# A change to a kernel

A Trainium2 kernel in Tile. Each change is traced through the code before it is run; then its result is given, and at the end why.

## The inputs

From the reference program:

~~~python
D_MODEL = 1024
BATCH = 1
SEQ = 512
DEPTH = 2
GRID_W = 64
N_MIXERS = 2
NA_HEADS = 16
NA_HEAD_DIM = D_MODEL // NA_HEADS
NA_ROWS_MAX = 8
NA_KW = 16
NA_QB = 16
NA_KC = NA_QB + NA_KW
NEG_INF = -1e30
RW_HEAD = 64
RW_HEADS = D_MODEL // RW_HEAD
RW_DECAY_LORA = max(32, int(round(1.8 * D_MODEL ** 0.5 / 32)) * 32)
RW_ICLR_LORA = max(32, int(round(1.8 * D_MODEL ** 0.5 / 32)) * 32)
RW_GATE_LORA = max(32, int(round(0.6 * D_MODEL ** 0.8 / 32)) * 32)
RW_GN_EPS = 64e-5
D_FF = 2816
LN_EPS = 1e-5
DN_ALPHA = (2 * DEPTH) ** 0.25
DN_BETA = (8 * DEPTH) ** -0.25
kernel_name = "hybrid_natten_rwkv7_macaron_deepnorm"
_drawn_inputs = setup_inputs
def setup_inputs(seed: int = 0) -> dict:
    key = jax.random.key(seed)
    ks = iter(jax.random.split(key, 32))
    D, F = D_MODEL, D_FF
    n_a = (DEPTH + 1) // 2
    n_b = DEPTH // 2
    nrm = lambda shape, s: jax.random.normal(next(ks), shape, jnp.float32) * s
    return {
        'x': nrm((BATCH, SEQ, D), 1.0),
        'ffn_w_in': nrm((DEPTH, 2, D, 2 * F), D ** -0.5),
        'ffn_w_out': nrm((DEPTH, 2, F, D), F ** -0.5 * DN_BETA),
        'ln_g': 1.0 + nrm((DEPTH, 3, D), 0.02),
        'ln_b': nrm((DEPTH, 3, D), 0.02),
        'na_w_qkv': nrm((n_a, D, 3 * D), D ** -0.5),
        'na_b_qkv': nrm((n_a, 3 * D), 0.02),
        'na_rpb': nrm((n_a, NA_HEADS, 2 * NA_ROWS_MAX - 1, 2 * NA_KW - 1), 0.02),
        'na_w_o': nrm((n_a, D, D), D ** -0.5 * DN_BETA),
        'na_b_o': nrm((n_a, D), 0.02),
        'rw_mix': jax.random.uniform(next(ks), (n_b, 6, D), jnp.float32),
        'rw_w_rkv': nrm((n_b, 3, D, D), D ** -0.5),
        'rw_w0': jax.random.uniform(next(ks), (n_b, 2, D), jnp.float32, -6.0, 0.0),
        'rw_w1': nrm((n_b, 2, D, RW_DECAY_LORA), D ** -0.5),
        'rw_w2': nrm((n_b, 2, RW_DECAY_LORA, D), 0.5 * RW_DECAY_LORA ** -0.5),
        'rw_a0': nrm((n_b, 2, D), 0.1),
        'rw_a1': nrm((n_b, 2, D, RW_ICLR_LORA), D ** -0.5),
        'rw_a2': nrm((n_b, 2, RW_ICLR_LORA, D), 0.5 * RW_ICLR_LORA ** -0.5),
        'rw_g1': nrm((n_b, D, RW_GATE_LORA), D ** -0.5),
        'rw_g2': nrm((n_b, RW_GATE_LORA, D), RW_GATE_LORA ** -0.5),
        'rw_k_k': 0.85 + nrm((n_b, D), 0.02),
        'rw_k_a': 1.0 + nrm((n_b, D), 0.02),
        'rw_r_k': nrm((n_b, RW_HEADS, RW_HEAD), 0.1),
        'rw_lnx_g': 1.0 + nrm((n_b, D), 0.02),
        'rw_lnx_b': nrm((n_b, D), 0.02),
        'rw_w_out': nrm((n_b, D, D), D ** -0.5 * DN_BETA),
    }
def setup_inputs(seed=0):
    import zlib
    import numpy as np
    out = dict(_drawn_inputs(seed))
    spreads = {}
    factors = {'na_b_qkv': 6.971,
     'na_rpb': 33.338,
     'na_b_o': 3.519,
     'rw_w1': 8.0,
     'rw_w2': 8.0,
     'rw_a0': 7.185,
     'rw_k_k': 64.0,
     'rw_k_a': 8.0,
     'rw_lnx_g': 28.653,
     'rw_lnx_b': 27.211}
    for name, (base, spread) in spreads.items():
        noise = np.random.default_rng([zlib.crc32(name.encode()), seed]).standard_normal(out[name].shape)
        drawn = base * np.exp(spread * noise) if base else spread * noise
        out[name] = __import__('jax').numpy.asarray(drawn.astype(out[name].dtype))
    for name, factor in factors.items():
        out[name] = (out[name] * factor).astype(out[name].dtype)
    return out
~~~

## The kernel

This version passes the check below. Parts that the changes do not touch are left out, as marked.

~~~python
import math
from contextlib import ExitStack, contextmanager
import numpy as np
import concourse.bass as bass
import concourse.tile as tile
from concourse import mybir
from concourse.masks import make_identity
F32 = mybir.dt.float32
BF16 = mybir.dt.bfloat16
F32R = mybir.dt.float32r
I32 = mybir.dt.int32
AF = mybir.ActivationFunctionType
ALU = mybir.AluOpType
AX = mybir.AxisListType
P = 128
D = 1024
S = 512
FF = 2816
NF = FF // P
ND = D // P
NT = S // P
ROWS = 8
GW = 64
QB = 16
KW = 16
NB = GW // QB
HEADS = 16
HD = 64
ALPHA = 4 ** 0.25
LN_EPS = 1e-5
NEG = -1e30
C_LNG, C_LNB, C_BQ, C_BK = 0, 6, 12, 13
C_MIX, C_A0, C_KK, C_KA, C_RK, C_XG, C_XB = 14, 20, 22, 23, 24, 25, 26
C_A0H, C_NKK, C_KKH, C_KA1, C_KA2 = 27, 29, 30, 31, 32
NCOLS, NCOLS_ALL = 27, 33
CH = 64
NC = S // CH
NU = 2 * NC
RING = 11
LEAD = 4
NBUF = 10
MANUAL = {mybir.EngineType.PE}
# ... lines 43 to 48 stand in the diff
HALF = (A, B)
def chunks(ap):
    return ap.rearrange("p (c t) -> p c t", t=CH)
def halves_of(ap):
    return ap.rearrange("p (h t) -> p h t", h=2)
def flat2(ap):
    return ap[:, :D], ap[:, D:]
def flat(ap):
    return ap.rearrange("p a b -> p (a b)")
class Trunk:
    def __init__(self, ctx, tc):
        self.tc = tc
        self.nc = tc.nc
        nc = self.nc
        self.const = ctx.enter_context(tc.tile_pool(name="const", bufs=1))
        self.ident = self.const.tile([P, P], F32, name="ident")
        make_identity(nc, self.ident)
        self.eps = self.const.tile([P, 1], F32, name="eps")
        nc.gpsimd.memset(self.eps, LN_EPS)
    @contextmanager
    def activations(self):
        with self.pool("sb") as self.sb:
            yield
    def ring(self, dtype=F32R):
        return self.sb.tile([P, 2 * D], dtype, name="ring", tag="ring", bufs=RING)
    def new_xT(self):
        return XT([self.sb.tile([P, 4 * D], F32R, name="xT", tag="xT", bufs=2) for _ in range(2)])
    def load_x(self, src):
        self.x = [self.sb.tile([P, D], F32, name=f"x{t}", tag="x", bufs=NT) for t in range(NT)]
        for t in range(NT):
            self.nc.sync.dma_start(self.x[t], src(t))
    def store_x(self, dst):
        for t in range(NT):
            self.nc.sync.dma_start(dst(t), self.x[t])
    def load_cols_params(self, cols):
        nc = self.nc
        self.cols = self.const.tile([P, NCOLS_ALL, ND], F32, name="cols")
        nc.sync.dma_start(self.cols[:, :NCOLS, :], cols)
        for dst, src, n, mul, add in ((C_A0H, C_A0, 2, 0.5, 0.0), (C_NKK, C_KK, 1, -1.0, 0.0), (C_KKH, C_KK, 1, 0.5, 0.0),
                                      (C_KA1, C_KA, 1, 0.5, 0.0), (C_KA2, C_KA, 1, -0.5, 1.0)):
            nc.vector.tensor_scalar(self.cols[:, dst : dst + n, :], self.cols[:, src : src + n, :], mul, add, ALU.mult, ALU.add)
    def col(self, i, c):
        return self.cols[:, i, c : c + 1]
    @contextmanager
    def psum(self, **banks):
        with self.tc.tile_pool(name="ps", bufs=1, space=bass.MemoryType.PSUM) as self.ps:
            self.banks = banks
            yield
    @contextmanager
    def weights(self, n, raw=2):
        with self.pool("w") as self.sb_w:
            self.nw, self.nraw = n, raw
            yield
    def pool(self, name):
# ... lines 103 to 116 stand in the diff
    def rsqrt(self, out, v, t, scale, eps):
        nc = self.nc
        nc.vector.tensor_scalar(v, v, scale, eps, ALU.mult, ALU.add)
        nc.vector.tensor_scalar(out.bitcast(I32), v.bitcast(I32), -0.5, 1597463007.0, ALU.mult, ALU.add)
        for _ in range(3):
            nc.vector.scalar_tensor_tensor(t, out, -0.5, out, ALU.mult, ALU.mult)
            nc.vector.tensor_tensor(t, t, v, ALU.mult)
            nc.vector.scalar_tensor_tensor(out, t, 1.5, out, ALU.add, ALU.mult)
    def tmp(self):
        return self.sb.tile([P, S], F32, name="tmp", tag="tmp", bufs=4)
    def load_cols(self, w, c0, ring=False):
        return self.load_unit(w[:, c0 : c0 + P].rearrange("(c p) f -> p c f", p=P), ND, ring)
    def load_rows(self, w, r0, c0=0, ring=False):
        return self.load_unit(w[r0 : r0 + P, c0 : c0 + D], None, ring)
    def split(self, h, l, raw, eng=None):
        self.nc.scalar.activation(h, raw, AF.Copy)
        (eng or self.nc.vector).tensor_tensor(l, raw, h.bitcast(F32), ALU.subtract)
# ... lines 134 to 138 left out
    def proj(self, u, pp, xT, half=None):
        for c in range(ND):
            cs = slice(c * P, (c + 1) * P)
            out = halves_of(pp) if half is None else halves_of(pp)[:, half]
            self.mm3(out, u[:, 0, cs], u[:, 1, cs], *xT.get(c, half), c == 0, c == ND - 1)
        return pp
    def proj_cols(self, u, xT):
        return self.proj(u, self.bank(), xT)
    def lead(self, cols, xT):
        us = [self.load_cols(w, c0, True) for w, c0 in cols]
        self.led = us, [self.bank() for _ in us], xT
        for i in range(2):
            for u, pp in list(zip(*self.led[:2]))[i * LEAD // 2 : (i + 1) * LEAD // 2]:
                self.proj(u, pp, xT, 0)
            yield
    def follow(self):
        us, pps, xT = self.led
# ... lines 156 to 158 left out
    def acc_rows(self, acc, u, lhs, ts, first, last):
        nc = self.nc
        for t in ts:
            ah, al = lhs(t)
# ... lines 163 to 166 left out
    def token_major(self, load, lhs, n, done, lag=LEAD, lead=None):
        acc = {(t, h): self.bank() for t in range(NT) for h in range(2)}
        units = {}
# ... lines 170 to 178 left out
        parts = self.lead(*lead) if lead else None
# ... lines 180 to 187 left out
    def ln_params(self, i):
        return (self.bcast(self.ln_g[i // 3, i % 3], self.sb, "gbc"),
                self.bcast(self.ln_b[i // 3, i % 3], self.sb, "bbc"))
# ... lines 191 to 196 left out
    def residual_norm(self, params, xT, scale=ALPHA):
        nc = self.nc
        gbc, bbc = params
        banks = []
        def done(t, acc):
            y = self.x[t]
            if xT is not None and not banks:
                banks.extend((self.bank(), self.bank()) for _ in range(NT))
            s0, s1, mu, va, rs = self.small("st", 5)
            hs = [slice(h * 512, (h + 1) * 512) for h in range(2)]
            for h, sm in zip(range(2), (s0, s1)):
                nc.vector.scalar_tensor_tensor(y[:, hs[h]], y[:, hs[h]], scale, acc[h], ALU.mult, ALU.add, accum_out=sm)
            nc.vector.tensor_scalar(mu, s0, s1, -1.0 / D, ALU.add, ALU.mult)
            nc.scalar.activation(self.tmp().bitcast(BF16), y, AF.Square, bias=mu, accum_out=va)
            nc.scalar.activation(rs, va, AF.Sqrt, scale=1.0 / D, bias=self.eps)
            yn = [self.tmp() for _ in range(2)]
            for h in range(2):
                nc.vector.scalar_tensor_tensor(yn[h], y[:, hs[h]], mu, gbc[:, hs[h]], ALU.add, ALU.mult)
            nc.vector.reciprocal(rs, rs)
            for h in range(2):
                nc.vector.scalar_tensor_tensor(y[:, hs[h]], yn[h], rs, bbc[:, hs[h]], ALU.mult, ALU.add)
            if xT is not None:
                self.to_channels(t, y, xT, banks[t])
        return done
# ... lines 221 to 224 left out
    def ffn_lead(w_in):
        return [(w_in, FF * i + f * P) for f in range(LEAD // 2) for i in range(2)]
    def ffn(self, xT, w_in, w_out, ln, nxt, lead=None):
        nc = self.nc
        a = [self.ring().rearrange("p (i c s) -> p i c s", i=2, c=2) for _ in range(NF // 2)]
        for f in range(NF):
# ... lines 231 to 238 left out
            raw = self.tmp()
            nc.vector.scalar_tensor_tensor(raw, pu, 0.5, s, ALU.mult, ALU.mult)
            self.split(h, l, raw)
        params = self.ln_params(ln)
        nxt = nxt()
# ... lines 244 to 251 left out
    def attention(self, xT, w_qkv, b_qkv, bias, mask, w_o, b_o, ln, lead):
        nc = self.nc
        pairs = HEADS // 2
        with self.pool("na") as pool:
# ... lines 256 to 266 left out
            def add_bias(t, acc):
                for h in range(2):
                    hs = slice(h * 512, (h + 1) * 512)
# ... lines 270 to 276 left out
            oT = XT([self.ring() for _ in range(4)])
            na.v = ((v[0], v[1]), (v2[0], v2[1]), (v2[1], v2[2]), (v[2], v[3]))
            for hp in range(-1, pairs + 1):
# ... lines 280 to 294 left out
                if hp == pairs // 2:
                    boc = self.raw()
                    nc.sync.dma_start(boc, b_o.rearrange("(o d) -> o d", o=1).broadcast_to([P, D]))
                    for x in self.x:
                        nc.vector.scalar_tensor_tensor(x, x, ALPHA, boc, ALU.mult, ALU.add)
            params = self.ln_params(ln)
            nxt = self.new_xT()
            self.token_major(
                lambda k, ring: self.load_rows(w_o, k * P, ring=ring),
                oT.tokens, ND,
                self.residual_norm(params, nxt, scale=1.0), lead=(lead, nxt))
        return nxt
    def rwkv_project(self, dram, xraw, w_rkv, w1, w2, a1, g1, g2, heads):
        nc = self.nc
        with self.pool("rwa") as pool:
            k_units = [self.load_rows(w_rkv[1], c * P, ring=True) for c in range(LEAD)]
            quarters = lambda: self.ring(F32).rearrange("p (c s) -> p c s", c=4)
            xx = [q[:, c, :] for q in (quarters(), quarters()) for c in range(4)]
            mixes = [self.new_xT(), XT([self.ring() for _ in range(4)])]
            evs, ev = quarters(), [0]
            wh, gh = ([x.rearrange("p (i s) -> p i s", i=2) for x in flat2(self.ring())] for _ in range(2))
            mixes.append(XT([self.sb.tile([P, D], F32R, name="xm", tag="x", bufs=NT) for _ in range(NT)]
                            + [x for _ in range(2) for x in flat2(self.ring())]))
            def evac():
                ev[0] += 1
                return evs[:, ev[0] % 4, :]
            def mixed(i):
                m = mixes.pop(0)
                mixes.append(m)
                for c in range(ND):
                    if i == 2:
                        (nc.gpsimd if c else nc.vector).tensor_tensor(xx[c], xraw[:, c, 0:S], xraw[:, c, 2 : S + 2], ALU.add)
                        nc.vector.scalar_tensor_tensor(xx[c], xx[c], 0.5, xraw[:, c, 1 : S + 1], ALU.mult, ALU.subtract)
                    raw = self.tmp()
                    nc.vector.scalar_tensor_tensor(raw, xx[c], self.col(C_MIX + i, c),
                                                   xraw[:, c, 1 : S + 1], ALU.mult, ALU.add)
                    self.split(*m.get(c), halves_of(raw))
                return m
            def store(dst, src):
# ... lines 334 to 342 stand in the diff
                u = k_units[c] if c < LEAD else self.load_rows(w_rkv[1], c * P)
# ... lines 344 to 349 stand in the diff
                store(dram["rkv"][1][:, o, :], acc[o])
                sq = self.tmp()
                nc.scalar.activation(sq, acc[o], AF.Square, scale=self.col(C_KK, o))
                if o == 0:
                    ss = self.bank()[:HEADS]
                nc.tensor.matmul(ss, heads_t[:, o, :], sq, start=o == 0, stop=o == ND - 1)
            iv = evac()[:HEADS]
# ... lines 357 to 367 stand in the diff
            for z in range(2):
                raw = self.tmp()[: CH + 1]
# ... lines 370 to 377 stand in the diff
                    for h in range(2):
                        pp = self.bank()
                        ws = slice(h * 512, h * 512 + 512)
                        ts = slice(t * P, t * P + P)
                        self.mm3(pp, *(wh[z][: CH + 1, i, ts] for i in range(2)), *(u[: CH + 1, i, ws] for i in range(2)), True, True)
                        th = evac()
# ... lines 384 to 391 stand in the diff
            nc.sync.dma_start(raw, g1[:, P:].rearrange("(c p) f -> p c f", p=P))
            self.split(u2[:, 0], u2[:, 1], raw)
            pg = [self.proj_cols(u, mg), self.bank()]
            for c in range(ND):
                self.mm3(halves_of(pg[1][:32, :]), u2[:, 0, c, :], u2[:, 1, c, :], *mg.get(c), c == 0, c == ND - 1)
            gn = (P, 32)
            for i, n in enumerate(gn):
                raw = self.tmp()[:n]
# ... lines 400 to 406 stand in the diff
                for i, n in enumerate(gn):
# ... lines 408 to 430 stand in the diff
    def __init__(self, k, pool, bias):
        self.k, self.nc, self.pool, self.bias = k, k.nc, pool, bias
        self.slots = [k.ring().rearrange("p (i h s) -> p i h s", i=2, h=2) for _ in range(2)]
        self.qk, self.den, self.sc = {}, {}, {}
    def tile(self, name, shape, bufs, dtype=F32):
        return self.pool.tile(shape, dtype, name=name, tag=name, bufs=bufs)
    def queries_keys(self, hp, pps):
        k, nc = self.k, self.nc
        qk = self.qk[hp] = self.slots[hp % 2]
        for i, pp in enumerate(pps):
            col = k.col((C_BQ, C_BK)[i], hp)
            nc.scalar.activation(qk[:, i, 0, :], pp, AF.Identity, bias=col)
            nc.vector.scalar_tensor_tensor(qk[:, i, 1, :], pp, col, qk[:, i, 0, :].bitcast(F32), ALU.add, ALU.subtract)
    def softmax(self, hp, hh):
# ... lines 445 to 447 left out
        rows = HALF[hh]
        bt = k.tmp()[:, : 48 * ROWS]
        nc.sync.dma_start(bt, self.bias[2 * hp + hh])
        nc.scalar.activation(bt, bt, AF.Copy, scale=HD ** 0.5)
        bm = self.tile("bm", [P, 3, 256], 2)
        for i, m0 in enumerate((16, 8, 0)):
            nc.gpsimd.tensor_tensor(bm[:, i, :], bt[:, m0 * ROWS : m0 * ROWS + 256], self.msk[:, i, :], ALU.add)
        sc = self.sc[hp, hh] = self.scores[(2 * hp + hh) % len(self.scores)].rearrange("p (b j) -> p b j", b=NB)
        mx = self.tile("mx", [P, 2, NB], 2)
        for b in range(NB):
            if b % 2 == 0:
                pb = k.bank()
            out = pb[:, (b % 2) * 256 : (b % 2) * 256 + 256]
            q = [qk[rows, 0, i, b * P : (b + 1) * P] for i in range(2)]
            kk = [qk[rows, 1, i, self.kt0[b] : self.kt0[b] + 256] for i in range(2)]
# ... lines 463 to 466 left out
        for b in range(NB):
            nc.scalar.activation(sc[:, b, :], sc[:, b, :], AF.Exp, bias=mx[:, 1, b : b + 1], scale=HD ** -0.5,
                                 accum_out=self.den[hp][:, b, hh : hh + 1])
    def transposes(self, hp, hh):
        k, nc = self.k, self.nc
        if hh == 0:
            self.po = k.bank()
        sc = self.sc.pop((hp, hh))
        self.pt = []
        for b2 in range(2):
            pt = self.tile("pt", [P, 2, 256], 2)
            pb = k.bank()
# ... lines 479 to 482 left out
            nc.scalar.activation(flat(pt), pb, AF.Copy)
            self.pt.append(pt)
    def values(self, hp, hh):
        nc = self.nc
        hs = slice((2 * hp + hh) * HD, (2 * hp + hh + 1) * HD)
        for b in range(NB):
            for c in range(2):
                nc.tensor.matmul(self.po[:, b * P + hh * 64 : b * P + hh * 64 + 64],
                                 self.pt[b // 2][:, b % 2, c * P : (c + 1) * P], self.v[b][c][:, hs], start=c == 0, stop=c == 1)
    def outputs(self, hp, oT):
        k, nc = self.k, self.nc
        rec = self.tile("rec", [P, NB, 2], 2)
        nc.vector.reciprocal(rec, self.den[hp])
        on = k.tmp().rearrange("p (g d) -> p g d", d=HD)
        nc.vector.tensor_tensor(on, self.po.rearrange("p (g d) -> p g d", d=HD),
                                rec.rearrange("p b (h o) -> p (b h) o", o=1).broadcast_to([P, NB * 2, HD]), ALU.mult)
        pb = k.bank()
        for b in range(NB):
# ... lines 501 to 530 stand in the diff
        i = self.free.pop(0)
        self.taken.setdefault((hp, q), []).append(i)
        self.st[hp].units.append(self.units[i])
# ... lines 534 to 541 stand in the diff
            list(self.gate(HEADS // 2 - 1))
    def slot(self, n):
        if n >= 1:
            self.finish(n - 1)
        if self.has(n + 1):
            self.invert(n + 1)
        if self.has(n + 2):
            wv = self.st[n + 2].wv = self.tile("wv", [P, ND, P])
            self.nc.sync.dma_start(wv, self.w_v[:, (n + 2) * P : (n + 3) * P].rearrange("(c p) f -> p c f", p=P))
# ... lines 551 to 557 stand in the diff
            work = (t for name in part for t in [next(g[name], None)] if t)
            if self.has(n):
                due = 0.0
                for s in range(4 * half, 4 * half + 4):
                    for room in self.step(n, s):
                        due += room
                        while due > 0:
                            due -= next(work, 100.0)
            for _ in work:
                pass
    @staticmethod
    def has(hp):
        return 0 <= hp < HEADS // 2
    def load(self, hp):
        k, nc, tile_ = self.k, self.nc, self.tile
        p = self.st[hp] = Pair()
        p.k, p.iv = (tile_(n, [P, S], b) for n, b in (("k", 2), ("iv", 1)))
        nc.sync.dma_start(p.k, self.dram["rkv"][1][:, hp, :])
        for h in range(2):
            nc.sync.dma_start(p.iv[HALF[h]], self.dram["iv"][2 * hp + h : 2 * hp + h + 1, :].broadcast_to([CH, S]))
        raw = tile_("a2r", [P, 2, P])
        nc.sync.dma_start(raw, self.a2[:, :, hp * P : (hp + 1) * P])
        p.a2u = self.pool.tile([P, 2, 2, P], F32R, name="a2u", tag="a2u", bufs=1)
        k.split(p.a2u[:, 0], p.a2u[:, 1], raw)
        p.pc = tile_("pc", [CH, NC, 2, 2], 4)
        p.qd = tile_("qd", [P, NU, 32], 2)
        p.qc = tile_("qc", [P, NU, 32], 2)
        p.units, p.ar, p.bk, p.pe = [], [], [], []
    def front(self, hp, z):
        k, nc, tile_ = self.k, self.nc, self.tile
        p = self.st[hp]
        way = slice(None, None, -1) if z else slice(None)
        if z == 0:
            p.r = tile_("r", [P, S])
# ... lines 592 to 603 left out
        e2 = tile_("e2", [P, S], 2)
        nc.scalar.activation(e2, pi, AF.Exp, scale=-1.0)
        th = tile_("th", [P, S], 2)
        nc.scalar.activation(th, pa, AF.Tanh, scale=0.5, bias=k.col(C_A0H + z, hp))
        ar = tile_("ar", [P, NC, 2, CH], 2)
        bk = tile_("bk", [P, NC, 2, CH], 2)
# ... lines 610 to 612 left out
        if z == 0:
            a1, a0, k1, k0, e1 = at[:, :, 1:], at[:, :, 0:1], kc[:, :, 1:], kc[:, :, 0:1], ec[:, :, : CH - 1]
        else:
            a1, a0, k1, k0, e1 = at[:, :, : 0 : -1], at[:, :, 0:1], kc[:, :, : CH - 1], kc[:, :, CH - 1 :], ec[:, :, 1:]
# ... lines 617 to 625 left out
        nc.scalar.activation(kz, th, AF.Identity, scale=k.col(C_KA1, hp), bias=k.col(C_KA2, hp))
# ... lines 627 to 637 left out
    def grams(self, hp, z):
        k, nc = self.k, self.nc
        p = self.st[hp]
        ar, bk = p.ar[z], p.bk[z]
        for q in range(2):
            x, az, _ = self.take(hp, z, q)
            ss, us = slice(q * 4, q * 4 + 4), slice(z * NC + q * 4, z * NC + q * 4 + 4)
            for h in range(2):
                hs = HALF[h]
# ... lines 647 to 650 left out
                src = pg.rearrange("p (u a t) -> p u a t", u=4, a=2)
                mask = self.mask[:, z].rearrange("p (o a) t -> p o a t", o=1)
# ... lines 653 to 662 left out
    def tails(self, hp, z):
        k, nc = self.k, self.nc
        p = self.st[hp]
        for q in range(2):
            for h in range(2):
                hs = HALF[h]
# ... lines 669 to 673 left out
    def values(self, hp):
# ... lines 675 to 686 left out
    def bonus(self, hp):
# ... lines 688 to 690 left out
        pr = k.bank("a")
        nc.tensor.matmul(pr, self.onesb, p.kz, start=True, stop=True)
# ... lines 693 to 695 left out
    def turn(self, hp):
        k, nc, tile_ = self.k, self.nc, self.tile
        p = self.st[hp]
        p.vt = tile_("vt", [P, NC, 2, 2, CH], 2)
# ... lines 700 to 727 left out
    def merge(self, hp):
# ... lines 729 to 731 left out
        for i, (_, az, _) in enumerate(p.units):
# ... lines 733 to 748 left out
        for i, (_, az, _) in enumerate(p.units):
# ... lines 750 to 752 left out
    def step(self, hp, s):
        k, nc, tile_ = self.k, self.nc, self.tile
        p = self.st[hp]
        vt = p.vt
        if s == 0:
            self.py[hp] = k.bank("y").rearrange("p (h t i) -> p h t i", h=2, t=NT)
        zh = [(z, h) for z in range(2) for h in range(2)]
        x, az, tb = zip(*(p.units[2 * z + s // 4] for z in range(2)))
        last = s == NC - 1
        pw = k.bank("c").rearrange("p (n z h i) -> p n z h i", n=2, z=2, h=2)
        tok = (s, NC - 1 - s)
        yo = {(z, h): self.py[hp][HALF[tok[z] % 2], h, tok[z] // 2] for z, h in zh}
        for z, h in zh:
            nc.tensor.matmul(pw[B, 0, z, h], x[z][:, h, s % 4, 0, :], vt[:, s, z, h], start=True, stop=True)
        mw = tile_("mw", [P, 2, 2, CH], 2)
        m, wr = mw[A], mw[B]
        nc.scalar.activation(wr, pw[B, 0], AF.Copy)
        if not last and s:
            pcb = p.pc[:, s].rearrange("p z (h o) -> p z h o", o=1).broadcast_to([CH, 2, 2, CH])
            nc.vector.tensor_tensor(m, vt[A, s], pcb, ALU.mult)
        for z, h in zh:
            nc.tensor.matmul(yo[z, h], x[z][:, h, s % 4, 1, :], vt[:, s, z, h], start=s + h == 0, stop=False)
        yield ROOM[0]
        for z, h in zh:
            nc.tensor.matmul(pw[A, 0, z, h], az[z][B, h, s % 4, :], wr[:, z, h], start=True, stop=True)
        nc.scalar.activation(vt[A, s], pw[A, 0], AF.Copy)
        yield ROOM[1]
        if not last:
            for z, h in zh:
                nc.tensor.matmul(pw[A, 1, z, h], tb[z][:, h, s % 4, :], vt[:, s, z, h], start=True, stop=True)
            if s:
                nc.vector.tensor_tensor(vt[A, s + 1], pw[A, 1], m, ALU.add)
            else:
                nc.vector.tensor_copy(vt[A, s + 1], pw[A, 1])
# ... lines 787 to 792 stand in the diff
        nc.scalar.activation(y, self.py.pop(hp).rearrange("p h t i -> p t h i"), AF.Copy)
        sm = tile_("sm", [P, 4, NT, 2], 2)
        def over(i):
            return sm[:, i].rearrange("p t (h o) -> p t h o", o=1).broadcast_to([P, NT, 2, CH])
        nc.vector.tensor_reduce(sm[:, 0], y, AX.X, ALU.add)
        nc.vector.tensor_scalar(sm[:, 0], sm[:, 0], 1.0 / HD, None, ALU.mult)
        nc.vector.tensor_tensor(y, y, over(0), ALU.subtract)
        y2 = tile_("yh", [P, NT, 2, CH])
        nc.scalar.activation(y2, y, AF.Square)
        nc.vector.tensor_reduce(sm[:, 1], y2, AX.X, ALU.add)
        k.rsqrt(sm[:, 2], sm[:, 1], sm[:, 3], 1.0 / HD, GN_EPS)
        nc.vector.tensor_tensor(y, y, over(2), ALU.mult)
    def gate(self, hp):
        k, nc = self.k, self.nc
        p = self.st.pop(hp)
        bon = p.bon
        g = self.tile("yh", [P, S])
        nc.sync.dma_start(g, self.dram["g"][:, hp, :])
        pt = k.bank("p")
        for t in range(NT):
            nc.tensor.transpose(pt[:, t * P : (t + 1) * P], flat(p.y[:, t]), k.ident)
        nc.vector.scalar_tensor_tensor(bon, pt, k.col(C_XG, hp), bon, ALU.mult, ALU.add)
        nc.vector.scalar_tensor_tensor(bon, bon, k.col(C_XB, hp), g, ALU.add, ALU.mult)
        nc.sync.dma_start(self.dram["o"][:, hp, :], bon)
        yield 0.43
class Pair:
    pass
class XT:
    def __init__(self, tiles):
        self.n = ND // len(tiles)
        self.s = [t.rearrange("p (i h c s) -> p i h c s", i=2, h=2, c=self.n) for t in tiles]
    def get(self, c, half=None):
        return tuple(self.s[c // self.n][:, i, :, c % self.n] if half is None else self.s[c // self.n][:, i, half, c % self.n]
                     for i in range(2))
    def tokens(self, c, t):
        return tuple(self.s[c // self.n][:, i, t // 2, c % self.n, t % 2 * P : (t % 2 + 1) * P] for i in range(2))
    def put(self, k, q, t, src):
        h, l = (self.s[q][:, j, t // 2, :, t % 2 * P : (t % 2 + 1) * P] for j in range(2))
        k.split(h, l, src.rearrange("p (n t) -> p n t", n=4))
class XRaw:
    def __init__(self, k, pool):
        self.x = pool.tile([P, ND, S + 2], F32, name="xraw")
        k.nc.vector.memset(self.x[:, :, 0:1], 0.0)
        k.nc.vector.memset(self.x[:, :, S + 1 : S + 2], 0.0)
    def put(self, k, q, t, src):
        for n in range(4):
            dst = self.x[:, 4 * q + n, 1 : S + 1].rearrange("p (r c) -> p r c", r=ROWS)[:, :, t * QB : (t + 1) * QB]
            src_n = src[:, n * P : (n + 1) * P].rearrange("p (c r) -> p r c", r=ROWS)
            if q:
                k.nc.vector.tensor_copy(dst, src_n)
            else:
                k.nc.scalar.activation(dst, src_n, AF.Copy)
def trunk_kernel(tc, x, ffn_w_in, ffn_w_out, ln_g, ln_b, cols, w_qkv, b_qkv, bias, mask, w_o, b_o,
                 w_rkv, w1, w2, a1, a2, g1, g2, rw_out, heads, tri, smask, onesb, eye, out):
    nc = tc.nc
    with ExitStack() as ctx:
        k = Trunk(ctx, tc)
        k.ln_g, k.ln_b = ln_g, ln_b
        k.load_cols_params(cols)
# ... lines 852 to 858 stand in the diff
        with k.activations(), k.psum(bank=8), k.weights(3):
            k.load_x(grid(x))
            xT = k.new_xT()
            for t in range(NT):
                k.to_channels(t, k.x[t], xT, (k.bank(), k.bank()))
            list(k.lead(k.ffn_lead(ffn_w_in[0, 0]), xT))
            xT = k.ffn(xT, ffn_w_in[0, 0], ffn_w_out[0, 0], 0, k.new_xT, k.attention_lead(w_qkv))
            xT = k.attention(xT, w_qkv, b_qkv, bias, mask, w_o, b_o, 1, k.ffn_lead(ffn_w_in[0, 1]))
            xT = k.ffn(xT, ffn_w_in[0, 1], ffn_w_out[0, 1], 2, k.new_xT, k.ffn_lead(ffn_w_in[1, 0]))
            with k.pool("xr") as xp:
                xraw = XRaw(k, xp)
                k.ffn(xT, ffn_w_in[1, 0], ffn_w_out[1, 0], 3, lambda: xraw)
# ... lines 871 to 880 stand in the diff
    q = np.arange(P)
    m, kr = np.arange(48), np.arange(ROWS)
    dr = np.broadcast_to(kr[None, None, :] - (q % ROWS)[:, None, None] + ROWS - 1, (P, 48, ROWS))
    dc = np.broadcast_to(m[None, :, None] - (q // ROWS)[:, None, None] - 1 + 16, (P, 48, ROWS))
    pad = np.pad(rpb, ((0, 0), (0, 0), (16, 17)))
    return np.ascontiguousarray(pad[:, dr, dc].reshape(HEADS, P, 48 * ROWS))
def window_mask():
    q = np.arange(P) // ROWS
    j = np.arange(256) // ROWS
    out = np.zeros((P, 3, 256), np.float32)
    for i, b in enumerate((0, 1, 3)):
        start = np.clip(b * QB + q - KW // 2, 0, GW - KW)[:, None]
        col = np.clip(b * QB - KW // 2, 0, GW - QB - KW) + j[None, :]
        out[:, i] = np.where((col >= start) & (col < start + KW), 0.0, NEG)
    return out
def scan_constants():
    p, t = np.arange(P)[:, None], np.arange(P)[None, :]
    same = p // CH == t // CH
    tri = np.stack([same & (p <= t), same & (p >= t)], 1)
    s, t = p % CH, np.arange(CH)[None, :]
    mask = np.stack([np.stack([s < t, m], 1) for m in (s <= t, s <= CH - 1 - t)], 1)
    eye = np.arange(32)[None, :, None] == 2 * np.arange(16)[None, None, :] + (np.arange(P) % 2)[:, None, None]
    heads = np.arange(HEADS)[None, None, :] == 2 * np.arange(ND)[None, :, None] + (np.arange(P) // CH)[:, None, None]
    f = lambda a: np.ascontiguousarray(a, dtype=np.float32)
    return dict(heads=f(heads), tri=f(tri), smask=f(mask), onesb=f(same), eye=f(eye))
def arrange(i):
    c = np.ascontiguousarray
    i = {n: np.asarray(a) for n, a in i.items()}
    vectors = [*i["ln_g"].reshape(-1, D), *i["ln_b"].reshape(-1, D), i["na_b_qkv"][0, :D], i["na_b_qkv"][0, D : 2 * D],
               *i["rw_mix"][0], *i["rw_a0"][0], i["rw_k_k"][0], i["rw_k_a"][0], i["rw_r_k"][0].reshape(-1),
               i["rw_lnx_g"][0], i["rw_lnx_b"][0]]
    a = dict(
        x=c(i["x"][0]), ffn_w_in=i["ffn_w_in"], ffn_w_out=i["ffn_w_out"], ln_g=i["ln_g"], ln_b=i["ln_b"],
        cols=c(np.stack([v.reshape(ND, P).T for v in vectors], 1)),
# ... lines 915 to 918 left out
        a1=c(i["rw_a1"][0].transpose(1, 0, 2).reshape(D, 2 * CH)), a2=c(np.stack([np.pad(i["rw_a2"][0][z], ((z * CH, CH - z * CH), (0, 0))) for z in range(2)], 1)),
        g1=i["rw_g1"][0], g2=i["rw_g2"][0], rw_out=i["rw_w_out"][0], **scan_constants())
    return {n: c(v) for n, v in a.items()}
def kernel(**inputs):
# ... lines 923 to 926 left out
    for name, a in arrange(inputs).items():
        arrays[f"in_{name}_dram"] = a
        args.append(nc.dram_tensor(f"in_{name}_dram", a.shape, mybir.dt.from_np(a.dtype), kind="ExternalInput").ap())
    args.append(nc.dram_tensor("out_0_dram", (1, S, D), F32, kind="ExternalOutput").ap())
# ... lines 931 to 934 left out
~~~

## The check

Each version is built for the chip and then run in the instruction-level simulator with its race detector on. The run must end, and the outputs must be finite and agree with the reference within bounds. A version can fail by a data race, a semaphore race, a deadlock, NaN or inf, wrong values, a read of memory that it has not written, or a refusal by the build. The simulator fills memory that was never written with NaN and refuses most reads of bytes that still belong to an earlier tile. Tile gives a tile its slot at its first write; tiles of one tag take their slots in the order in which the code first writes them, while other ready work may be reordered; a deadlock over slots is found when the kernel is built.

## Change 1, to the kernel above

~~~diff
--- before.py
+++ after.py
@@ -43,6 +43,14 @@
 ROOM = (0.8, 1.1, 1.0)
 ORDER = ("front1 front1 values values grams0 grams0 grams0 grams0 values values values values tails0 tails0 tails0 tails0",
          "grams1 grams1 gate grams1 grams1 turn values turn values tails1 tails1 tails1 tails1 front0 merge front0 bonus merge")
+WR_FIRST = (1, 4, 6, 7)
+EDGE = {-2: ("front1 front1 r r r r grams0 r grams0 r grams0 r grams0 r grams1 r grams1 r grams1 r grams1",
+             "values values values values values values values values r r tails0 tails0 tails0 tails0 r r front0 front0 r r r r tails1 tails1 tails1 tails1 bonus"),
+        -1: ("front1 front1 r r r r values values values values grams0 grams0 grams0 grams0 values values values values tails0 tails0 tails0 tails0",
+             "grams1 r grams1 r grams1 r grams1 r turn turn r tails1 tails1 tails1 tails1 front0 merge front0 bonus merge"),
+        6: ("o o o o o gate" + 9 * " o", "o turn o turn" + 10 * " o" + " merge merge"),
+        7: ("o o o o gate" + 8 * " o", 20 * " o")}
+EARLY = 5
 DECAY = math.exp(-0.5)
 GN_EPS = 64e-5
 A, B = slice(0, 64), slice(64, 128)
@@ -103,14 +111,14 @@
         return self.tc.tile_pool(name=name, bufs=1)
     def bank(self, tag="bank"):
         return self.ps.tile([P, 512], F32, name=tag, tag=tag, bufs=self.banks.get(tag))
-    def load_unit(self, src, chunks=None, ring=False):
+    def load_unit(self, src, chunks=None, ring=False, eng=None):
         rows = P if chunks else src.shape[0]
         raw = self.raw()
         u = self.ring() if ring else self.sb_w.tile([P, 2 * D], F32R, name="w", tag="w", bufs=self.nw)
         u = u.rearrange("p (i f) -> p i f", i=2)
         dst = raw[:rows] if chunks is None else raw.rearrange("p (c f) -> p c f", c=chunks)
         self.nc.sync.dma_start(dst, src)
-        self.split(u[:rows, 0, :], u[:rows, 1, :], raw[:rows], self.nc.gpsimd)
+        self.split(u[:rows, 0, :], u[:rows, 1, :], raw[:rows], eng or self.nc.gpsimd)
         return u
     def raw(self):
         return self.sb_w.tile([P, 1024], F32, name="raw", tag="raw", bufs=self.nraw)
@@ -334,9 +342,14 @@
                 t = evac()
                 nc.scalar.activation(t, src, AF.Copy)
                 nc.sync.dma_start(dst, t)
-            def rkv(i, m, cs):
-                for c in cs:
-                    store(dram["rkv"][i][:, c, :], self.proj_cols(self.load_cols(w_rkv[i], c * P), m))
+            def raws(i, dst):
+                for c in range(ND):
+                    t = self.tmp()
+                    nc.vector.scalar_tensor_tensor(t, xx[c], self.col(C_MIX + i, c), xraw[:, c, 1 : S + 1], ALU.mult, ALU.add)
+                    nc.sync.dma_start(dst[:, c, :], t)
+                    yield c, t
+            wr = self.raw().rearrange("p (c f) -> p c f", c=ND)
+            nc.sync.dma_start(wr, w_rkv[0][:, :P].rearrange("(c p) f -> p c f", p=P))
             mk, mw = mixed(2), mixed(1)
             acc = [self.bank() for _ in range(ND)]
             for c in range(ND):
@@ -344,6 +357,8 @@
                 for o in range(ND):
                     self.mm3(halves_of(acc[o]), u[:, 0, o * P : (o + 1) * P], u[:, 1, o * P : (o + 1) * P],
                              *mk.get(c), c == 0, c == ND - 1)
+            ma = mixed(4)
+            list(raws(3, dram["xv"]))
             heads_t = self.tmp()[:, : ND * HEADS].rearrange("p (c h) -> p c h", c=ND)
             nc.sync.dma_start(heads_t, heads)
             for o in range(ND):
@@ -357,11 +372,6 @@
             nc.vector.tensor_scalar(iv, ss, 1e-24, None, ALU.max)
             nc.vector.reciprocal(iv, iv)
             nc.sync.dma_start(dram["iv"], iv)
-            for c in range(ND):
-                t = self.tmp()
-                nc.vector.scalar_tensor_tensor(t, xx[c], self.col(C_MIX + 3, c), xraw[:, c, 1 : S + 1], ALU.mult, ALU.add)
-                nc.sync.dma_start(dram["xv"][:, c, :], t)
-            mr = mixed(0)
             pw = self.proj_cols(self.load_cols(w1, 0), mw)
             wt = evac()
             nc.scalar.activation(wt, pw, AF.Tanh)
@@ -370,8 +380,12 @@
                 nc.sync.dma_start(raw[0:CH], wt[z * CH : (z + 1) * CH])
                 nc.vector.memset(raw[CH:], 1.0)
                 self.split(wh[z][: CH + 1, 0, :], wh[z][: CH + 1, 1, :], raw)
-            rkv(0, mr, range(2))
-            ma = mixed(4)
+            pr = self.bank()
+            for c, t in raws(0, dram["xr"]):
+                nc.tensor.matmul(pr, wr[:, c, :], t, start=c == 0, stop=c == ND - 1)
+            store(dram["rkv"][0][:, 0, :], pr)
+            store(dram["ah"], self.proj_cols(self.load_cols(a1, 0), ma))
+            mg = mixed(5)
             for z in range(2):
                 u = self.load_unit(w2[z])
                 for t in range(NT):
@@ -384,8 +398,6 @@
                         nc.scalar.activation(th, pp, AF.Tanh, scale=0.5)
                         nc.vector.tensor_scalar(th, th, -0.5 * DECAY, -0.5 * DECAY, ALU.mult, ALU.add)
                         nc.sync.dma_start(dram["lw"][:, z, t, ws], th)
-            mg = mixed(5)
-            store(dram["ah"], self.proj_cols(self.load_cols(a1, 0), ma))
             u = self.load_cols(g1, 0)
             u2 = pool.tile([P, 2, ND, 32], F32R, name="g1b")
             raw = self.tmp()[:, : ND * 32].rearrange("p (c f) -> p c f", c=ND)
@@ -400,7 +412,6 @@
                 nc.scalar.activation(raw, pg[i][:n], AF.Tanh, scale=0.5)
                 nc.vector.tensor_scalar(raw, raw, 0.5, 0.5, ALU.mult, ALU.add)
                 self.split(gh[i][:n, 0, :], gh[i][:n, 1, :], raw)
-            rkv(0, mr, range(2, 4))
             ug = [self.load_rows(g2, 0), self.load_unit(g2[P:, :])]
             for c in range(ND):
                 pp = self.bank()
@@ -408,23 +419,25 @@
                     cs = slice(c * P, c * P + P)
                     self.mm3(pp, ug[i][:n, 0, cs], ug[i][:n, 1, cs], gh[i][:n, 0, :], gh[i][:n, 1, :], i == 0, i == 1)
                 store(dram["g"][:, c, :], pp)
-            rkv(0, mr, range(4, ND))
-    def rwkv_scan(self, dram, consts, a2, w_v):
+    def rwkv_scan(self, dram, consts, a2, w_r, w_v, w_out):
         with self.pool("rwb") as pool:
-            scan = Scan(self, pool, dram, consts, a2, w_v)
+            scan = Scan(self, pool, dram, consts, a2, w_r, w_v, w_out)
             scan.run()
-    def rwkv_out(self, o, w_out, ln, lead):
-        params = self.ln_params(ln)
+    def rwkv_out(self, x, o, w_out, ln, lead):
         oT = self.new_xT()
-        for c in range(ND):
+        units = []
+        for c in range(EARLY, ND):
             raw = self.tmp()
             self.nc.sync.dma_start(raw, o[:, c, :])
             self.split(*oT.get(c), halves_of(raw))
+            units.append(self.load_unit(w_out[c * P : (c + 1) * P, :], None, True, self.nc.vector))
+        self.load_x(x)
+        params = self.ln_params(ln)
         nxt = self.new_xT()
         self.token_major(
-            lambda k, ring: self.load_rows(w_out, k * P, ring=ring),
-            oT.tokens, ND,
-            self.residual_norm(params, nxt), lead=(lead, nxt))
+            lambda k, ring: units[k],
+            lambda k, t: oT.tokens(EARLY + k, t), ND - EARLY,
+            self.residual_norm(params, nxt, scale=1.0), 1, lead=(lead, nxt))
         return nxt
 class Heads:
     kt0 = (0, 64, 192, 256)
@@ -501,30 +514,61 @@
             nc.tensor.transpose(pb[:, b * P : (b + 1) * P], flat(on[:, 2 * b : 2 * b + 2, :]), k.ident)
         k.split(*oT.get(hp), halves_of(pb))
 class Scan:
-    def __init__(self, k, pool, dram, consts, a2, w_v):
-        self.k, self.nc, self.pool, self.dram, self.a2, self.w_v = k, k.nc, pool, dram, a2, w_v
+    def __init__(self, k, pool, dram, consts, a2, w_r, w_v, w_out):
+        self.k, self.nc, self.pool, self.dram, self.a2, self.w_r, self.w_v, self.w_out = k, k.nc, pool, dram, a2, w_r, w_v, w_out
         nc = self.nc
         self.tri = pool.tile([P, 2, P], F32, name="tri")
         self.mask = pool.tile([P, 2, 2, CH], F32, name="mask")
         self.onesb = pool.tile([P, P], F32, name="onesb")
         self.eye = consts["eye"]
-        for n in ("tri", "mask", "onesb"):
-            nc.sync.dma_start(getattr(self, n), consts[n])
-        raw = self.tile("e", [P, S], 2)
-        nc.sync.dma_start(raw, dram["ah"])
         self.ah = pool.tile([P, 2, S], F32R, name="ah")
-        k.split(self.ah[:, 0, :], self.ah[:, 1, :], raw)
         self.xv = pool.tile([P, ND, S], F32, name="xv")
-        for c in range(ND):
-            nc.sync.dma_start(self.xv[:, c, :], dram["xv"][:, c, :])
+        self.consts = consts
         self.units = [(pool.tile([P, 2, 4, 2, CH], F32, name=f"xs{i}"), pool.tile([P, 2, 4, CH], F32, name=f"az{i}"),
                        pool.tile([P, 2, 4, CH], F32, name=f"tb{i}")) for i in range(NBUF)]
-        for _, az, _ in self.units:
-            nc.gpsimd.memset(az[96:P, :, :, 0:32], 0.0)
+        self.clear(self.units[:-2])
         self.free = list(range(NBUF))
         self.taken, self.st, self.py = {}, {}, {}
     def tile(self, tag, shape, bufs=1):
         return self.pool.tile(shape, F32, name=tag, tag=tag, bufs=bufs)
+    def clear(self, units):
+        for _, az, _ in units:
+            self.nc.gpsimd.memset(az[96:P, :, :, 0:32], 0.0)
+    def receptances(self):
+        nc = self.nc
+        one = lambda ap: ap.rearrange("p a b c d -> p (a b c d)")
+        two = lambda ap: ap.rearrange("p a b c -> p (a b c)")
+        xr = [h for x, az, tb in self.units[-2:] for h in (one(x)[:, :S], one(x)[:, S:], two(az), two(tb))]
+        for c in range(ND):
+            nc.sync.dma_start(xr[c], self.dram["xr"][:, c, :])
+        w = {}
+        def load(hp, ap):
+            w[hp] = ap.rearrange("p (c f) -> p c f", c=ND)
+            nc.sync.dma_start(w[hp], self.w_r[:, hp * P : (hp + 1) * P].rearrange("(c p) f -> p c f", p=P))
+        for hp, i in zip(WR_FIRST, (4, 5, 6, 7)):
+            load(hp, one(self.units[i][0]))
+            if hp == 1:
+                for c in range(ND):
+                    nc.sync.dma_start(self.xv[:, c, :], self.dram["xv"][:, c, :])
+        rest = [hp for hp in range(1, ND) if hp not in WR_FIRST]
+        order = WR_FIRST + tuple(rest)
+        while rest:
+            pair, rest = rest[:2], rest[2:]
+            vt = self.tile("vt", [P, NC, 2, 2, CH], 2)
+            for i, hp in enumerate(pair):
+                load(hp, one(vt)[:, i * D : (i + 1) * D])
+        for hp in order:
+            pr = self.k.bank("y")
+            for c in range(ND):
+                nc.tensor.matmul(pr, w[hp][:, c, :], xr[c], start=c == 0, stop=c == ND - 1)
+                if c % 2 and c < ND - 1:
+                    yield 1.7
+            t = self.tile(("yh", "yt")[hp % 2], [P, S])
+            nc.scalar.activation(t, pr, AF.Copy)
+            nc.sync.dma_start(self.dram["rkv"][0][:, hp, :], t)
+            if hp == order[-1]:
+                self.clear(self.units[-2:])
+            yield 1.7
     def take(self, hp, z, q):
         if q == 0:
             self.free += self.taken.pop((hp - 2, 0) if z else (hp - 3, 1), [])
@@ -534,8 +578,15 @@
         return self.units[i]
     def run(self):
         with self.k.tc.manual_schedule(engines=MANUAL):
+            raw = self.tile("e", [P, S], 2)
+            for dst, src in ((raw, self.dram["ah"]), (self.tri, self.consts["tri"])):
+                self.nc.sync.dma_start(dst, src)
             self.load(0)
+            self.k.split(self.ah[:, 0, :], self.ah[:, 1, :], raw)
             list(self.front(0, 0))
+            for n in ("mask", "onesb"):
+                self.nc.sync.dma_start(getattr(self, n), self.consts[n])
+            self.rs, self.out = self.receptances(), self.outs()
             for n in range(-2, HEADS // 2):
                 self.slot(n)
             self.finish(HEADS // 2 - 1)
@@ -551,7 +602,8 @@
         g = {name: self.has(m) and getattr(self, name.rstrip("012"))(m, *a) or iter(()) for name, m, *a in (
             ("front1", n + 2, 1), ("front0", n + 3, 0), ("grams0", n + 2, 0), ("grams1", n + 2, 1), ("tails0", n + 2, 0),
             ("tails1", n + 2, 1), ("values", n + 2), ("gate", n - 1), ("bonus", n + 2), ("turn", n + 1), ("merge", n + 1))}
-        parts = [ORDER[0].split(), ORDER[1].split()]
+        g["r"], g["o"] = self.rs, self.out
+        parts = [part.split() for part in EDGE.get(n, ORDER)]
         for half, part in enumerate(parts):
             if half and self.has(n + 3):
                 self.load(n + 3)
@@ -787,6 +839,30 @@
         for z, h in zh:
             nc.tensor.matmul(yo[z, h], az[z][A, h, s % 4, :], vt[A, s, z, h], start=False, stop=last and h == 1)
         yield ROOM[2]
+    def outs(self):
+        nc = self.nc
+        rows = lambda ap, k: ap[k * P : (k + 1) * P, :]
+        w = [self.tile(n, [P, NC, 2, CH], 2).rearrange("p a b c -> p (a b c)") for n in ("ar", "ar", "bk", "bk")]
+        w += [self.tile("wv", [P, ND, P]).rearrange("p a b -> p (a b)"),
+              self.units[self.taken[5, 1][0]][0].rearrange("p a b c d -> p (a b c d)")]
+        for i in range(EARLY - 1):
+            nc.sync.dma_start(self.xv[:, i, :], self.dram["o"][:, i, :])
+            nc.sync.dma_start(w[i], rows(self.w_out, i))
+        for n, (t, h) in enumerate((t, h) for t in range(NT) for h in range(2)):
+            hs = slice(h * 512, (h + 1) * 512)
+            x = self.tile(("e", "e2", "th")[n % 3], [P, S], 2)
+            nc.sync.dma_start(x, rows(self.dram["x"], t)[:, hs])
+            acc = self.k.bank("ag"[n % 2])
+            for i in range(EARLY):
+                if n == 0 and i == EARLY - 1:
+                    nc.sync.dma_start(self.xv[:, i, :], self.dram["o"][:, i, :])
+                    nc.sync.dma_start(w[i], rows(self.w_out, i))
+                nc.tensor.matmul(acc, self.xv[:, i, t * P : (t + 1) * P], w[i][:, hs], start=i == 0, stop=i == EARLY - 1)
+                if i < EARLY - 1:
+                    yield 0.86
+            nc.vector.scalar_tensor_tensor(x, x, ALPHA, acc, ALU.mult, ALU.add)
+            nc.sync.dma_start(rows(self.dram["x"], t)[:, hs], x)
+            yield 0.86
     def finish(self, hp):
         k, nc, tile_ = self.k, self.nc, self.tile
         y = self.st[hp].y = tile_("yt", [P, NT, 2, CH])
@@ -852,7 +928,7 @@
         dp = ctx.enter_context(tc.tile_pool(name="dram", bufs=1, space=bass.MemoryType.DRAM))
         def dt(name, shape):
             return dp.tile(shape, F32, name=name)
-        dram = dict(rkv=[dt(f"d_{n}", [P, ND, S]) for n in "rkv"], xv=dt("d_xv", [P, ND, S]), g=dt("d_g", [P, ND, S]), o=dt("d_o", [P, ND, S]),
+        dram = dict(rkv=[dt(f"d_{n}", [P, ND, S]) for n in "rkv"], xr=dt("d_xr", [P, ND, S]), xv=dt("d_xv", [P, ND, S]), g=dt("d_g", [P, ND, S]), o=dt("d_o", [P, ND, S]),
                     ah=dt("d_ah", [P, S]), lw=dt("d_lw", [P, 2, NT, D]), iv=dt("d_iv", [HEADS, S]), x=dt("d_x", [S, D]))
         grid = lambda ap: lambda t: ap.rearrange("(r c) d -> c r d", r=ROWS)[t * QB : (t + 1) * QB]
         rows = lambda ap: lambda t: ap[t * P : (t + 1) * P, :]
@@ -871,10 +947,9 @@
                 k.store_x(grid(dram["x"]))
                 k.rwkv_project(dram, xraw.x, w_rkv, w1, w2, a1, g1, g2, heads)
         with k.psum(a=2, g=2, p=1, c=1, y=2):
-            k.rwkv_scan(dram, dict(tri=tri, mask=smask, onesb=onesb, eye=eye), a2, w_rkv[2])
+            k.rwkv_scan(dram, dict(tri=tri, mask=smask, onesb=onesb, eye=eye), a2, w_rkv[0], w_rkv[2], rw_out)
         with k.activations(), k.psum(bank=8), k.weights(3):
-            k.load_x(rows(dram["x"]))
-            xT = k.rwkv_out(dram["o"], rw_out, 4, k.ffn_lead(ffn_w_in[1, 1]))
+            xT = k.rwkv_out(rows(dram["x"]), dram["o"], rw_out, 4, k.ffn_lead(ffn_w_in[1, 1]))
             k.ffn(xT, ffn_w_in[1, 1], ffn_w_out[1, 1], 5, lambda: None)
             k.store_x(rows(out[0]))
 def bias_grid(rpb):
~~~

### Trace

1. Hunks in order.
 - Constants: `WR_FIRST`, `EDGE`, `EARLY = 5`.
 - `load_unit`: gains `eng`.
 - `rwkv_project`: `rkv` goes, `raws` and `wr` (tag "raw", bufs 2) arrive, and `mixed` is called in the order 2, 1, 4, 5.
 - `rwkv_scan`, `rwkv_out`: new arguments, three late units, `scale=1.0`, lag 1.
 - `Scan.__init__`, `clear`, `receptances`: use units 4..9, "vt", "yh", "yt", bank "y", `xv`, DRAM `xr`.
 - `run`: moves loads of `ah`, `tri`, `mask`, `onesb`.
 - `slot`: takes `EDGE`, adds "r" and "o".
 - `outs`: uses "ar", "bk", "wv", "e", "e2", "th", banks "a"/"g", DRAM `o` and `x`.
 - `trunk_kernel`: DRAM `d_xr` and the new calls.

2. `mixes` holds m0, m1, m2. `mixed(2)` takes m0, `mixed(1)` m1, `mixed(4)` m2, `mixed(5)` m0 again. The last readers of m0 are the `acc[o]` products, emitted before. m1 is read by `self.proj_cols(self.load_cols(w1, 0), mw)` and is not rewritten after. m2 feeds `ah`, with nothing rewriting it. `xx` is made inside `mixed(2)`, ahead of both `raws` calls.

3. Can `wr` starve "raw"? It holds one of two buffers from before `mixed(2)` until `nc.tensor.matmul(pr, wr[:, c, :], t, ...)`. Between them, rows 4..7 of `w_rkv[1]` and `w1` each need a raw that is released by their own split. One buffer serves them in turn if slots come from a free pool, as Tile's allocator does. The `pr` chain depends on no later raw, so no cycle forms. `wr` and `t` are both F32, the bank is 512 wide, and start/stop fall at c = 0 and 7.

4. `receptances` storage. Unit x is 2*4*2*64 = 1024 floats, az and tb 512 each. Units 8 and 9 give 4 + 4 = 8 `xr` slices of 512, one per c. Weights 1, 4, 6, 7 sit in x of units 4..7 (8*128 = 1024). `rest` is 2, 3, 5: the first "vt" tile (2048 floats) holds 2 and 3, the second holds 5. Every weight read was loaded.

5. Is the generator finished in time? Each hp yields at c = 1, 3, 5 and once at its end: 4, so 28 in all. "r" in slot -2: 4 + 7 = 11, then 2 + 2 + 4 = 8, making 19. Slot -1: 4 makes 23, the four after `grams1` make 27, the one after `turn turn` makes 28. The last call runs `self.clear(self.units[-2:])`.

6. Unit order by `take`: hp 0 takes 0..3, hp 1 takes 4..7 in slot -1, `grams0` of hp 2 takes 8, 9 in slot 0. Weights in units 4..7 are read in calls 1..16, all in slot -2 (19 calls). Units 8 and 9 are read until call 28 and cleared there, before slot 0. az of units 4..7 is untouched, so its zeros from `self.units[:-2]` remain.

7. "vt" on the manually ordered PE. `turn(0)` is the third "vt" tile and needs the tile of weights 2 and 3, whose reads are calls 17..24; 27 calls precede `turn`. The other tile, hp 5, ends at call 28, before `turn(1)` in slot 0. No later PE instruction is needed for an earlier slot.

8. DRAM `rkv[0]`: hp 0 is stored in the projection. `front0` of hp 1 runs in slot -2 part 1, after call 4 stored hp 1. hp 2 is stored at call 20, before slot -1 part 1; hp 3 at 24, before slot 0. The rest follow by call 28. Each read has an earlier writer in code order, so the dependency exists. Tags "yh"/"yt" and bank "y" are otherwise first used by `finish(0)` and `step(0, 0)`, later.

9. `EDGE[-2]` reorders. `grams1(0)` now precedes values and `tails0`, and `front0(1)` precedes `tails1(0)`. The third "ar"/"bk" pair takes the buffers of (0,0), whose `tails0` precedes it; those of (0,1) are kept for `tails1`. Counts match `ORDER`: values 8, grams 4 and 4, tails 4 and 4, front 2 and 2. Whether `tails1` reads another single-buffer tag written by `front` is in lines left out.

10. Moved loads in `run`: `ah` and `tri` are written before `front(0, 0)`. `mask` is written before `grams`, `onesb` before `bonus`. `xv` is loaded at call 1, before values in part 1.

11. `outs` starts in slot 6. Is `self.taken[5, 1]` present? The key is (hp, q). `take(5,0,1)` and `take(5,1,1)` append units 2 and 4, and the key would be popped only by `take(8,0,0)`, which never comes. The entry is w[5], while i reaches only 4, so it is unused. w[0..3] are two "ar" and two "bk", 1024 floats each. Their last users are grams and tails of hp 7 in slot 5 as far as printed. `xv` is last read by values of hp 7, also in slot 5.

12. DRAM `o`: gate(4) runs in slot 5, so chunks 0..4 exist before the first "o". The 8 groups of 5 yields are 40. Slot 6 gives 14 + 12 = 26, slot 7 gives 12 + 20 = 32, so all finish. At the first `turn` 15 calls are done, a closed group. At the second `turn` one "g" bank is open (n = 3), and at `merge` one again (n = 5). Tags "a" and "g" have 2 banks each, so one remains; how many `turn` and `merge` need at once is in lines left out.

13. Arithmetic: lhsT `xv[:, i, t*P:...]` is channel by token, rhs is rows i*128 of `w_out`, giving tokens by 512. `x*ALPHA + acc` goes back to the same rows of `x`. `rwkv_out` reloads them with `scale=1.0` and adds chunks 5..7 through `oT.tokens(EARLY + k, t)`. 5 + 3 = 8, none doubled. Vector reads one PSUM operand, which is legal. The in-place DRAM `x` accesses go through one tracked tile; the Trainium skill says a DMA reading another's bytes must wait on its completion semaphore, and Tile places that wait.

14. `rwkv_out` space: chunks 5..7 lie in the second `oT` tile; the first is never written or read, hence takes no slot. Ring use is 3 units plus 4 lead units, within 11. `token_major` with n = 3 and lag 1 rests on lines left out.

15. No printed line gives a fault. The riskiest new access is the borrowing of units 8 and 9 and "vt", closed by the count of exactly 28 "r" calls and the final `clear`. The residual risk is a bank or slot cycle in hidden `turn`, `merge`, `tails` or `token_major` lines, which would show as a deadlock. The forecast is a pass.

Verdict before the run: it passes the check (chance of passing: 80 in 100).

### Result

The version passed the check.

## Why change 1 passed

A near version produced NaN or inf:

~~~text
NonfiniteError: d_r_74 has 65536 nan elements, 100%
~~~

From that version to this one:

~~~diff
--- before.py
+++ after.py
@@ -48,5 +48,5 @@
              "values values values values values values values values r r tails0 tails0 tails0 tails0 r r front0 front0 r r r r tails1 tails1 tails1 tails1 bonus"),
         -1: ("front1 front1 r r r r values values values values grams0 grams0 grams0 grams0 values values values values tails0 tails0 tails0 tails0",
-             "grams1 grams1 grams1 grams1 turn turn tails1 tails1 tails1 tails1 front0 merge front0 bonus merge"),
+             "grams1 r grams1 r grams1 r grams1 r turn turn r tails1 tails1 tails1 tails1 front0 merge front0 bonus merge"),
         6: ("o o o o o gate" + 9 * " o", "o turn o turn" + 10 * " o" + " merge merge"),
         7: ("o o o o gate" + 8 * " o", 20 * " o")}
@@ -552,4 +552,5 @@
                     nc.sync.dma_start(self.xv[:, c, :], self.dram["xv"][:, c, :])
         rest = [hp for hp in range(1, ND) if hp not in WR_FIRST]
+        order = WR_FIRST + tuple(rest)
         while rest:
             pair, rest = rest[:2], rest[2:]
@@ -557,5 +558,5 @@
             for i, hp in enumerate(pair):
                 load(hp, one(vt)[:, i * D : (i + 1) * D])
-        for hp in WR_FIRST + tuple(hp for hp in range(1, ND) if hp not in WR_FIRST):
+        for hp in order:
             pr = self.k.bank("y")
             for c in range(ND):
@@ -563,9 +564,9 @@
                 if c % 2 and c < ND - 1:
                     yield 1.7
-            if hp == ND - 1:
-                self.clear(self.units[-2:])
             t = self.tile(("yh", "yt")[hp % 2], [P, S])
             nc.scalar.activation(t, pr, AF.Copy)
             nc.sync.dma_start(self.dram["rkv"][0][:, hp, :], t)
+            if hp == order[-1]:
+                self.clear(self.units[-2:])
             yield 1.7
     def take(self, hp, z, q):
~~~

The place easiest to break is the hand-counted schedule of `receptances`. It needs 4 calls for each of 7 pairs, 28 in all, and a "r" missing from `EDGE` leaves the rest undone, because `slot` drains only the names in `part`. Slot -2 gives 11 + 8 = 19 calls, and slot -1 gives 4, then 5 from `"grams1 r grams1 r grams1 r grams1 r turn turn r ..."`: 28.

The near version lacked those 5 and stopped at 23. In the order 1, 4, 6, 7, 2, 3, 5 the store of pair 3 belongs to call 24 and that of pair 5 to call 28. Neither slice of `dram["rkv"][0]` was written, and unwritten memory holds NaN. The message's 65536 elements are 128 × 512, one such slice, 100% NaN. It names no pair; pair 3 is likely, since `front` needs it first.

The near version also cleared at `hp == ND - 1`, the fourth pair in order. That zeroes `az[96:P, :, :, 0:32]` of the last two units, where `xr[2]` and `xr[6]` live, before pairs 2, 3 and 5 read them. By the code this gives finite wrong values (not run alone). `if hp == order[-1]` puts the clear after the last reads. The deciding rule, that every slice is stored before `front` loads it, comes from the code.

On a chip. No chip run of this version is shown, and a pass in the simulator leaves that open.

The trace in hindsight. The forecast was right. Steps 5 and 8 decided it: 19, 23, 27 and 28 calls recount correctly, and each pair's store precedes its `front`. Step 6 closed the early clear. Units 2 and 4 for `self.taken[5, 1]` in step 11 and the 26 and 32 calls of step 12 also recount. 

Step 9 rested on left-out lines for `tails1`, step 12 for the banks of `turn` and `merge`, step 14 for `token_major`; step 3 assumed the allocator serves the second raw buffer in turn. The pass settles these four doubts for the build and the simulator only.

To carry over. When a generator is advanced by names in a hand-written schedule, count its yields against the scheduled calls, and check that each store's call precedes its reader. Where its work order is permuted, check that cleanup follows the last item of that order, not the largest index.
